# A change to a kernel

A Trainium2 kernel in Tile for eight cores. Each change is traced through the code before it is run; then its result is given, and at the end why.

## The inputs

From the reference program:

~~~python
D_MODEL = 1024
BATCH = 1
SEQ = 1024
DEPTH = 1
GRID_W = 64
CTX_LEN = 256
MIX_W = D_MODEL
F_GROUPS = 4
F_DIM = D_MODEL // 8
FOURIER_W = F_GROUPS * F_DIM
GDN_HEADS = 4
GDN_DK = D_MODEL // 8
GDN_DV = D_MODEL // 8
QK_W = GDN_HEADS * GDN_DK
V_W = GDN_HEADS * GDN_DV
IN_W = FOURIER_W + 2 * QK_W + 2 * V_W + 4 * GDN_HEADS
SHORT_CONV = 3
CHUNK = 64
D_FF = ((8 * D_MODEL // 3 + 127) // 128) * 128
EPS = 1e-6
kernel_name = "hybrid_fourier_gdn_convglu_dit"
_drawn_inputs = setup_float32
def setup_float32(seed: int = 0) -> dict:
    key = jax.random.key(0)
    ks = jax.random.split(key, 20)
    f32 = jnp.float32
    def nrm(k, shape, s):
        return jax.random.normal(k, shape, f32) * s
    L = DEPTH
    x = nrm(ks[0], (BATCH, SEQ, D_MODEL), 1.0)
    c = nrm(ks[1], (BATCH, D_MODEL), 1.0)
    ctx = nrm(ks[2], (BATCH, CTX_LEN, D_MODEL), 1.0)
    c_ctx = nrm(ks[3], (D_MODEL,), 1.0)
    w_ada = nrm(ks[4], (L, D_MODEL, 6 * D_MODEL), 0.5 * D_MODEL ** -0.5)
    b_ada = nrm(ks[5], (L, 6 * D_MODEL), 0.02)
    g_pre_mix = 1.0 + nrm(ks[6], (L, D_MODEL), 0.1)
    g_post_mix = 1.0 + nrm(ks[7], (L, D_MODEL), 0.1)
    g_pre_ffn = 1.0 + nrm(ks[8], (L, D_MODEL), 0.1)
    g_post_ffn = 1.0 + nrm(ks[9], (L, D_MODEL), 0.1)
    w_in = nrm(ks[10], (L, D_MODEL, IN_W), D_MODEL ** -0.5)
    w_qkv_conv = nrm(ks[11], (L, SHORT_CONV, 2 * QK_W + V_W), SHORT_CONV ** -0.5)
    a_log = jnp.log(jax.random.uniform(ks[12], (L, 2, GDN_HEADS), f32, minval=1.0, maxval=16.0))
    dt = jnp.exp(jax.random.uniform(ks[13], (L, 2, GDN_HEADS), f32,
                                    minval=math.log(1e-3), maxval=math.log(1e-1)))
    dt_bias = dt + jnp.log(-jnp.expm1(-dt))
    g_gdn = 1.0 + nrm(ks[14], (L, GDN_DV), 0.1)
    w_fourier = nrm(ks[15], (L, F_GROUPS, F_DIM, F_DIM), F_DIM ** -0.5)
    w_out = nrm(ks[16], (L, MIX_W, D_MODEL), MIX_W ** -0.5)
    w_up = nrm(ks[17], (L, D_MODEL, 2 * D_FF), D_MODEL ** -0.5)
    w_dwc = nrm(ks[18], (L, 3, 3, D_FF), 1.0 / 3.0)
    w_down = nrm(ks[19], (L, D_FF, D_MODEL), D_FF ** -0.5)
    return {"x": x, "c": c, "ctx": ctx, "c_ctx": c_ctx, "w_ada": w_ada, "b_ada": b_ada,
            "g_pre_mix": g_pre_mix, "g_post_mix": g_post_mix, "g_pre_ffn": g_pre_ffn,
            "g_post_ffn": g_post_ffn, "w_in": w_in, "w_qkv_conv": w_qkv_conv, "a_log": a_log,
            "dt_bias": dt_bias, "g_gdn": g_gdn, "w_fourier": w_fourier, "w_out": w_out,
            "w_up": w_up, "w_dwc": w_dwc, "w_down": w_down}
def setup_float32(seed=0):
    import zlib
    import numpy as np
    out = dict(_drawn_inputs(seed))
    spreads = {}
    factors = {'ctx': 19.384, 'c_ctx': 21.404, 'g_gdn': 2.798}
    for name, (base, spread) in spreads.items():
        noise = np.random.default_rng([zlib.crc32(name.encode()), seed]).standard_normal(out[name].shape)
        drawn = base * np.exp(spread * noise) if base else spread * noise
        out[name] = __import__('jax').numpy.asarray(drawn.astype(out[name].dtype))
    for name, factor in factors.items():
        out[name] = (out[name] * factor).astype(out[name].dtype)
    return out
def setup_inputs():
    return {k: jnp.asarray(v).astype(jnp.bfloat16) for k, v in setup_float32(0).items()}
~~~

## The kernel

This version passes the check below. Parts that the changes do not touch are left out, as marked.

~~~python
import numpy as np
import ml_dtypes
from concourse import mybir
import concourse.bass as bass
BF = mybir.dt.bfloat16
F32 = mybir.dt.float32
ACT = mybir.ActivationFunctionType
ALU = mybir.AluOpType
G = [list(range(8))]
NC = 10
CT = (128, 128, 96)
LEVELS = (2, 4, 8, 16, 32, 64)
# ... lines 13 to 22 left out
    ident = np.eye(128)
    anti = ident[::-1]
    perm = np.zeros((8, 128, 257))
# ... lines 26 to 28 left out
        perm[r, r, 256] = 1
# ... lines 30 to 37 left out
    maskadd = np.concatenate([np.where(q >= j, 0, big), np.where(q > j, 0, big)], axis=1)
# ... lines 39 to 43 left out
    cbf = np.concatenate([anti, cc, maskadd, m1] + lv, axis=1)
    sel = np.zeros((32, 10, 128), np.float32)
    for c in range(10):
        sel[[c, 10 + c, 20 + c], c] = 1
    triu = (j <= q).astype(np.float32)
    cf = np.concatenate([triu, np.ones((128, 128))], axis=1).astype(np.float32)
    return _bf(perm), _bf(cs.reshape(8, 128, 8 * 256)), _bf(cbf), np.ascontiguousarray(cf), _bf(sel.reshape(32, 1280))
def kernel(tc, ins, outs):
    nc = tc.nc
    pid = nc.partition_id()
    hh = pid // 2
    dd = pid % 2
    out = outs[0]
    x, ctx, w_in = ins["x"], ins["ctx"], ins["w_in"]
    perm_np, cs_np, cbf_np, cf_np, sel_np = _constants()
    perm_d = nc.inline_tensor(perm_np, name="perm_c")
    cs_d = nc.inline_tensor(cs_np, name="cs_c")
    cbf_d = nc.inline_tensor(cbf_np, name="cbf_c")
    cf_d = nc.inline_tensor(cf_np, name="cf_c")
    sel_d = nc.inline_tensor(sel_np, name="sel_c")
    mm = nc.tensor.matmul
    V, S, P = nc.vector, nc.scalar, nc.gpsimd
    ld = nc.sync.dma_start
    def T(pool, shape, dt=BF, name=None, tag="", bufs=None, offset=None):
        kw = {} if offset is None else {"offset": offset}
        return pool.tile(shape, dt, name=name, tag=tag or name, bufs=bufs, **kw)
    with tc.sbuf_pool(name="cp", bufs=1) as cp, tc.sbuf_pool(name="xp", bufs=1) as xp, \
            tc.sbuf_pool(name="hp", bufs=1) as hp, tc.sbuf_pool(name="wp", bufs=1) as wp, \
            tc.psum_pool(name="pp", bufs=8) as pp:
        def ps(name="ps"):
            return pp.tile([128, 512], F32, name=name, tag="ps")
        mod1 = T(cp, [128, 4], F32, "mod1")
        mod1_all = T(cp, [128, 8, 4], F32, "mod1_all")
# ... lines 77 to 81 left out
        u_all = T(cp, [128, 8, 512], BF, "u_all")
        osend = T(cp, [128, 8, 128], BF, "osend")
# ... lines 84 to 89 left out
        perm, ident = permt[:, 0:128], permt[:, 128:256]
        cbf = T(cp, [128, cbf_np.shape[1]], BF, "cbf")
        cf = T(cp, [128, 256], F32, "cf")
        sel = T(cp, [32, 10, 128], BF, "sel")
        anti = cbf[:, 0:128]
        ccos, csin = cbf[:, 128:256], cbf[:, 256:384]
        maskadd = cbf[:, 384:640]
        m1 = cbf[:, 640:768]
        lvm = [cbf[:, 768 + 64 * k:832 + 64 * k] for k in range(6)]
        triu, onesf = cf[:, 0:128], cf[:, 128:256]
        onesb = T(cp, [128, 128], BF, "onesb")
        sm = T(cp, [128, 16], F32, "sm")
# ... lines 102 to 104 left out
        mhalf, eps = sm[:, 0:1], sm[:, 1:2]
        with tc.collective(replica_groups=G, shared_outs=[t[:] for t in [mod1_all, modc_all, mod2_all, u_all, orecv] + h2_all], sems=12) as cc:
            sems = list(cc.sems)
            def allgather(dst, src):
                sem = sems.pop()
                n = cc.remote_dma_broadcast_einops(dst, src, remote_sem=sem, repeat="R p f -> S p R f")
                cc.wait_inc(sem, n, acquire=[dst])
            def alltoall(dst, src):
                sem = sems.pop()
                n = cc.remote_dma_broadcast_einops(dst, src, remote_sem=sem, rearrange="R p S f -> S p R f")
                cc.wait_inc(sem, n, acquire=[dst])
            c2r = T(cp, [128, 2, 8], BF, "c2r")
# ... lines 117 to 119 left out
            wada1 = T(cp, [128, 8, 256], BF, "wada1")
            ld(out=wada1[:], in_=ins["w_ada"][0][:, bass.ds(pid * 256, 256)].rearrange("(p k) n -> p k n", p=128))
            ld(out=permt[:], in_=perm_d[bass.ds(pid, 1)].rearrange("o p f -> (o p) f"))
            brow = T(cp, [24, 2, 128], BF, "brow")
            S.dma_start(out=brow[0:16, 0, :], in_=ins["b_ada"][0][0:2048].rearrange("(t p) -> t p", p=128))
            S.dma_start(out=brow[16:24, 0, :], in_=ins["g_pre_mix"][0].rearrange("(t p) -> t p", p=128))
            xt = [T(xp, [128, 1024], BF, f"xt{c}", offset=2048 * c) for c in range(NC)]
            def ldx(c):
                src, n, i = (ctx, 2, c) if c < 2 else (x, 8, c - 2)
                ld(out=xt[c][:], in_=src[0][bass.ds((dd * (n - 1 - 2 * i) + i) * 128, 128), :])
            wqkv = T(wp, [128, 8, 3, 128], BF, "wqkv", offset=0)
            for c in range(4):
                ldx(c)
            wab = T(cp, [128, 8, 2], BF, "wab")
            for t in range(2):
                P.dma_start(out=wab[:, :, t:t + 1], in_=w_in[0][:, bass.ds(dd * 4 + hh + (2560 + 8 * t), 1)].rearrange("(k p) n -> p k n", p=128))
            cw = T(cp, [128, 3, 3], BF, "cw")
            for j in range(3):
                P.dma_start(out=cw[:, :, j:j + 1], in_=ins["w_qkv_conv"][0][bass.ds(dd * (2 - 2 * j) + j, 1)].rearrange("o (t g p) -> p t (o g)", p=128, g=4)[:, :, bass.ds(hh, 1)])
            al = T(cp, [1, 2], BF, "al")
            P.dma_start(out=al[:, 0:1], in_=ins["a_log"][0])
# ... lines 141 to 191 stand in the diff
            ss = T(cp, [128, 16], F32, "ss")
            rs = T(cp, [128, 16], F32, "rs")
            junk = T(cp, [128, 1024], BF, "junk")
# ... lines 195 to 200 stand in the diff
            def sumsq(src, col, act):
                if act:
# ... lines 203 to 387 stand in the diff
            UW = T(cp, [128, NC, 2, 128], BF, "UW", tag="sq")
            Xl = [T(hp, [128, NC, 128], BF, f"X{i}", offset=2560 * i) for i in range(6)]
            MT = T(hp, [128, NC, 128], BF, "MT", offset=15360)
            RT = T(hp, [128, NC, 128], BF, "RT", offset=17920)
            TT = T(cp, [128, NC, 128], BF, "TT", tag="hTo")
            Tm = T(cp, [128, NC, 128], BF, "Tm")
# ... lines 394 to 417 stand in the diff
                if c < NC - 1:
                    pst = ps("pst")
                    mm(pst[:, 0:128], GA[:, c, 0, :], UW[:, c, 0, :], start=True, stop=c == 0)
                    if c:
                        mm(pst[:, 0:128], MT[:, c, :], Sp[:], start=False, stop=True)
                    Sn = T(cp, [128, 128], BF, "Sn", bufs=3)
                    V.tensor_copy(Sn[:], pst[:, 0:128])
                    state[0] = Sn
                if c >= 2:
                    po = ps("po")
# ... lines 428 to 434 stand in the diff
                    return t[:, b0:b0 + nb, :].rearrange("p c (b o s) -> p c b o s", o=2, s=s)[:, :, :, h, :]
                def col1(t, c, s, h):
                    return t[:, b0 + c, :].rearrange("p (b o s) -> p b o s", o=2, s=s)[:, :, h, :]
# ... lines 438 to 469 left out
                for c in range(b0, b0 + nb):
                    puw = ps("puw")
                    mm(puw[:, 0:256], TT[:, c, :], F[:, c, :, :], start=True, stop=True)
                    S.copy(UW[:, c, :, :], puw[:, 0:256].rearrange("p (a b) -> p a b", a=2))
                    yield
# ... lines 475 to 481 stand in the diff
                        scan(done[0])
                        done[0] += 1
                    yield
            yTf = T(cp, [128, 4, 128], BF, "yTf")
            yTd = T(cp, [128, 4, 128], BF, "yTd")
            bc = T(cp, [128, 2, 1024], BF, "bc")
            A2 = T(cp, [128, 8], F32, "A2")
# ... lines 489 to 506 stand in the diff
                m2 = T(cp, [2, 256], F32, "m2")
                V.tensor_tensor(m2[:], pm2[0:2, 0:256], b2[:], op=ALU.add)
                pgt = ps("pgt")
                mm(pgt[0:2, 0:256], permt[0:8, 256:257].broadcast_to([8, 2]), g8[:], start=True, stop=True)
# ... lines 511 to 533 stand in the diff
                V.scalar_tensor_tensor(A2[:], A2[:], 1.0, bcol[:, 1, 16:24], op0=ALU.add, op1=ALU.mult)
                yield
                for r in range(4):
                    pbc = ps("pbc")
                    mm(pbc[:], onesb[0:1, :], mod2_all[0:1, 2 * r:2 * r + 2, :], start=True, stop=True)
# ... lines 539 to 559 left out
            for n in range(2):
                for k in range(4):
                    mm(pys[n][:], yTf[:, k, :], wout[k][:, n * 512:(n + 1) * 512], start=k == 0, stop=False)
            po2 = ps("po2")
            ov = orecv[:].rearrange("p (h d) e -> p h d e", d=2)
# ... lines 565 to 570 stand in the diff
                if h % 2 == 0:
                    S.activation(junk[:, sl], po2[:, sl], ACT.Square, accum_out=oss[:, h:h + 1])
                else:
                    V.tensor_tensor(osb[:, sl], po2[:, sl], zs[:, sl], op=ALU.mult)
            for h in (1, 3, 0, 2):
                sl = slice(h * 128, (h + 1) * 128)
                if h % 2 == 1:
                    S.activation(junk[:, sl], po2[:, sl], ACT.Square, accum_out=oss[:, h:h + 1])
                else:
                    V.tensor_tensor(osb[:, sl], po2[:, sl], zs[:, sl], op=ALU.mult)
# ... lines 581 to 587 stand in the diff
                    S.activation(Po[:], ident, ACT.Copy, scale=oss[:, 4 + h:5 + h])
                mm(pot[:, h * 128:(h + 1) * 128], osb[:, h * 128:(h + 1) * 128], Po[:], start=True, stop=True)
            S.copy(yTd[:, 0:2, :], pot[:, 0:256].rearrange("p (h t) -> p h t", h=2))
            V.tensor_copy(yTd[:, 2:4, :], pot[:, 256:512].rearrange("p (h t) -> p h t", h=2))
            x2 = T(cp, [128, 1024], F32, "x2", tag="kq")
# ... lines 593 to 616 left out
            for hf in range(2):
                pt = ps("pt")
# ... lines 619 to 687 left out
~~~

## The check

Each version is built for the chip and then run in the instruction-level simulator with its race detector on. The run must end, and the outputs must be finite and agree with the reference within bounds. A version can fail by a data race, a semaphore race, a deadlock, NaN or inf, wrong values, a read of memory that it has not written, or a refusal by the build. The simulator fills memory that was never written with NaN and refuses most reads of bytes that still belong to an earlier tile. Tile gives a tile its slot at its first write; tiles of one tag take their slots in the order in which the code first writes them, while other ready work may be reordered; a deadlock over slots is found when the kernel is built. The race detector takes semaphore waits and drains, with what follows from them, as order. Queue order serves between TensorE's matmuls and transposes, except in the row-tile case below; on another engine it does not order a compute instruction's write after an earlier compute instruction's read, whatever the distance. It also counts as data races, when nothing orders them, two engines on one PSUM bank and 32-partition quadrant, reads included; two matmuls from different row tiles of one tiling mode into one bank and quadrant; and two Pool instructions in which different Q7 cores both read or both write the same 16 partitions, the cores being counted from each operand's start partition. A wait on an engine's compute instruction covers its earlier compute instructions. Most reads of SBUF or PSUM bytes last written under another tensor's name are refused, padding included.

## Change 1, to the kernel above

~~~diff
--- before.py
+++ after.py
@@ -141,51 +141,36 @@
             P.dma_start(out=al[:, 1:2], in_=ins["dt_bias"][0])
             ce = T(cp, [128, 2, 8], F32, "ce")
             c2 = T(cp, [128, 8, 2], BF, "c2")
-            S.activation(ce[:], c2r[:], ACT.Exp, scale=-1.0)
-            V.tensor_scalar(ce[:], ce[:], 1.0, None, op0=ALU.add)
-            V.reciprocal(ce[:], ce[:])
-            V.tensor_tensor(c2[:].rearrange("p k s -> p s k"), c2r[:], ce[:], op=ALU.mult)
-            pm = ps("pm")
-            for j in range(2):
-                for k in range(8):
-                    mm(pm[:, 2 * j:2 * j + 2], wada1[:, k, j * 128:(j + 1) * 128], c2[:, k, :], start=k == 0, stop=k == 7)
-            V.tensor_copy(mod1[:], pm[:, 0:4])
-            allgather(mod1_all[:], mod1[:])
-            V.tensor_copy(wqkv[0:1, 0, 0, 0:1], mod1[0:1, 0:1])
-            for t in range(3):
-                ld(out=wqkv[:, :, t, :], in_=w_in[0][:, bass.ds(hh * 128 + 512 * (t + 1), 128)].rearrange("(k p) n -> p k n", p=128))
-            for c in range(4, NC):
-                ldx(c)
-            ld(out=cf[:], in_=cf_d[:])
-            ld(out=cbf[:], in_=cbf_d[:])
             xo = T(cp, [128, 1024], BF, "xo")
-            ld(out=xo[:], in_=x[0][bass.ds(pid * 128, 128), :])
             wu = T(wp, [128, 8, 512], BF, "wu", offset=18432)
-            ld(out=wu[:], in_=w_in[0][:, 0:512].rearrange("(k p) n -> p k n", p=128))
             wz = T(wp, [128, 8, 512], BF, "wz", offset=26624)
-            ld(out=wz[:], in_=w_in[0][:, 2048:2560].rearrange("(k p) n -> p k n", p=128))
-            ld(out=sel[:], in_=sel_d[:].rearrange("p (c t) -> p c t", c=10))
-            wadac = T(wp, [128, 8, 256], BF, "wadac", offset=43008)
-            ld(out=wadac[:], in_=ins["w_ada"][0][:, bass.ds(pid * 256 + 3072, 256)].rearrange("(p k) n -> p k n", p=128))
             cst = T(cp, [128, 8, 256], BF, "cst")
-            ld(out=cst[:], in_=cs_d[bass.ds(pid, 1)].rearrange("o p (r n) -> (o p) r n", r=8))
             wf = T(cp, [128, 4, 128], BF, "wf")
-            ld(out=wf[:], in_=ins["w_fourier"][0].rearrange("g m d -> m g d"))
-            ld(out=brow[0:16, 1, :], in_=ins["b_ada"][0][3072:5120].rearrange("(t p) -> t p", p=128))
-            ld(out=brow[16:24, 1, :], in_=ins["g_pre_ffn"][0].rearrange("(t p) -> t p", p=128))
             g8 = T(cp, [8, 256], BF, "g8")
-            ld(out=g8[0:4, :], in_=ins["g_post_mix"][0].rearrange("(t n) -> t n", t=4))
-            ld(out=g8[4:8, :], in_=ins["g_post_ffn"][0].rearrange("(t n) -> t n", t=4))
             b2 = T(cp, [2, 256], BF, "b2")
-            ld(out=b2[:], in_=ins["b_ada"][0:1, bass.ds((pid // 4) * 2048 + pid * 256 + 2048, 256)].broadcast_to([2, 256]))
             gg = T(cp, [128, 128], BF, "gg")
-            ld(out=gg[:], in_=ins["g_gdn"][0:1, :].broadcast_to([128, 128]))
             dwr = T(cp, [9, 352], BF, "dwr")
-            ld(out=dwr[:], in_=ins["w_dwc"][0].rearrange("a b n -> (a b) n"))
+            def more_loads():
+                for t in range(3):
+                    ld(out=wqkv[:, :, t, :], in_=w_in[0][:, bass.ds(hh * 128 + 512 * (t + 1), 128)].rearrange("(k p) n -> p k n", p=128))
+                for c in range(4, NC):
+                    ldx(c)
+                ld(out=cf[:], in_=cf_d[:])
+                ld(out=cbf[:], in_=cbf_d[:])
+                ld(out=xo[:], in_=x[0][bass.ds(pid * 128, 128), :])
+                ld(out=wu[:], in_=w_in[0][:, 0:512].rearrange("(k p) n -> p k n", p=128))
+                ld(out=wz[:], in_=w_in[0][:, 2048:2560].rearrange("(k p) n -> p k n", p=128))
+                ld(out=sel[:], in_=sel_d[:].rearrange("p (c t) -> p c t", c=10))
+                ld(out=cst[:], in_=cs_d[bass.ds(pid, 1)].rearrange("o p (r n) -> (o p) r n", r=8))
+                ld(out=wf[:], in_=ins["w_fourier"][0].rearrange("g m d -> m g d"))
+                ld(out=brow[0:16, 1, :], in_=ins["b_ada"][0][3072:5120].rearrange("(t p) -> t p", p=128))
+                ld(out=brow[16:24, 1, :], in_=ins["g_pre_ffn"][0].rearrange("(t p) -> t p", p=128))
+                ld(out=g8[0:4, :], in_=ins["g_post_mix"][0].rearrange("(t n) -> t n", t=4))
+                ld(out=g8[4:8, :], in_=ins["g_post_ffn"][0].rearrange("(t n) -> t n", t=4))
+                ld(out=b2[:], in_=ins["b_ada"][0:1, bass.ds((pid // 4) * 2048 + pid * 256 + 2048, 256)].broadcast_to([2, 256]))
+                ld(out=gg[:], in_=ins["g_gdn"][0:1, :].broadcast_to([128, 128]))
+                ld(out=dwr[:], in_=ins["w_dwc"][0].rearrange("a b n -> (a b) n"))
             bcol = T(cp, [128, 2, 24], F32, "bcol")
-            pb = ps("pb")
-            mm(pb[:, 0:24], brow[:, 0, :], ident[0:24, 0:24], start=True, stop=True)
-            V.tensor_copy(bcol[:, 0, :], pb[:, 0:24])
             A1 = T(cp, [128, 8, 2], F32, "A1")
             B1 = T(cp, [128, 8, 2], F32, "B1")
             B1b = T(cp, [128, 8, 2], BF, "B1b")
@@ -195,6 +180,17 @@
             junk2 = T(cp, [128, 1024], BF, "junk2")
             hT = T(hp, [128, 8, NC * 128], BF, "hT", offset=0)
             hTo = T(cp, [128, 8, 128], BF, "hTo")
+            ws = [T(wp, [128, 8, 384], BF, f"ws{s}", offset=6144 * (s + 1)) for s in range(2)]
+            wabs = T(cp, [128, 2, 8, 2], BF, "wabs")
+            bias = T(cp, [128, 12], F32, "bias")
+            nega = T(cp, [128, 1], F32, "nega")
+            rawp = T(wp, [128, 3, 1284], BF, "rawp", offset=34816)
+            cdg = T(cp, [128, 9, 128], BF, "cdg", tag="QD")
+            cwf = T(cp, [128, 3, 3], F32, "cwf")
+            kq = T(cp, [128, NC, 2, 128], BF, "kq")
+            vT = T(cp, [128, NC, 128], BF, "vT")
+            ET = T(wp, [128, NC, 256], BF, "ET", offset=43008)
+            chunks = ((0, 256, 1), (256, 512, 259), (768, 512, 771))
             def rstd(dst, src, n, w):
                 V.tensor_scalar(dst, src, 1.0 / n, 1e-6, op0=ALU.mult, op1=ALU.add)
                 P.tensor_tensor(dst, dst, mhalf.broadcast_to([128, w]), op=ALU.pow)
@@ -203,185 +199,262 @@
                     S.activation(junk[:], src, ACT.Square, accum_out=ss[:, col:col + 1])
                 else:
                     V.scalar_tensor_tensor(junk2[:], src, 1.0, src, op0=ALU.mult, op1=ALU.mult, accum_out=ss[:, col:col + 1])
-            def norm_pair(c):
-                sumsq(xt[c][:], c, True)
-                sumsq(xt[c + 1][:], c + 1, False)
+            def rst(c):
                 rstd(rs[:, c:c + 2], ss[:, c:c + 2], 1024, 2)
-                for e in (c, c + 1):
-                    Pd = T(cp, [128, 128], BF, "Pd", bufs=3)
-                    V.tensor_scalar(Pd[:], perm, rs[:, e:e + 1], None, op0=ALU.mult)
-                    for k0 in (0, 4):
-                        pt = ps("pt")
-                        for k in range(4):
-                            mm(pt[:, k * 128:(k + 1) * 128], xt[e][:, (k0 + k) * 128:(k0 + k + 1) * 128], Pd[:], start=True, stop=True)
-                        dst = hT[:, k0:k0 + 4, e * 128:(e + 1) * 128]
-                        srcv = pt[:].rearrange("p (k t) -> p k t", k=4)
-                        (V.tensor_copy if k0 == 0 else S.copy)(dst, srcv)
-            norm_pair(0)
-            m1v = mod1_all[:].rearrange("p r (j s) -> p (r j) s", s=2)
-            for s in range(2):
-                V.tensor_tensor(B1[:, :, s], m1v[:, 0:8, s], bcol[:, 0, 0:8], op=ALU.add)
-                V.tensor_tensor(A1[:, :, s], m1v[:, 8:16, s], bcol[:, 0, 8:16], op=ALU.add)
-                V.scalar_tensor_tensor(A1[:, :, s], A1[:, :, s], 1.0, bcol[:, 0, 16:24], op0=ALU.add, op1=ALU.mult)
-            V.tensor_copy(B1b[:], B1[:])
-            ws = [T(wp, [128, 8, 384], BF, f"ws{s}", offset=6144 * (s + 1)) for s in range(2)]
-            norm_pair(2)
-            def scale_weights(s):
-                for k in range(8):
+            def diag(c):
+                Pd = T(cp, [128, 128], BF, "Pd", bufs=3)
+                V.tensor_scalar(Pd[:], perm, rs[:, c:c + 1], None, op0=ALU.mult)
+                return Pd
+            def turn(c, Pd):
+                for k0 in (0, 4):
+                    pt = ps("pt")
+                    for k in range(4):
+                        mm(pt[:, k * 128:(k + 1) * 128], xt[c][:, (k0 + k) * 128:(k0 + k + 1) * 128], Pd[:], start=True, stop=True)
+                    dst = hT[:, k0:k0 + 4, c * 128:(c + 1) * 128]
+                    srcv = pt[:].rearrange("p (k t) -> p k t", k=4)
+                    (V.tensor_copy if k0 == 0 else S.copy)(dst, srcv)
+            def scale_weights(s, ks):
+                for k in ks:
                     V.tensor_scalar(ws[s][:, k, :], wqkv[:, k, :, :].rearrange("p t n -> p (t n)"), A1[:, k, s:s + 1], None, op0=ALU.mult)
-            scale_weights(1)
-            wabs = T(cp, [128, 2, 8, 2], BF, "wabs")
-            for s in range(2):
-                V.tensor_tensor(wabs[:, s, :, :], wab[:], A1[:, :, s:s + 1].broadcast_to([128, 8, 2]), op=ALU.mult)
-            pbi = ps("pbi")
-            for t in range(3):
-                for k in range(8):
-                    mm(pbi[:, 2 * t:2 * t + 2], wqkv[:, k, t, :], B1b[:, k, :], start=k == 0, stop=k == 7)
-            pbb = ps("pbb")
-            for s in range(2):
-                for k in range(8):
-                    mm(pbb[:, 2 * s:2 + 2 * s], B1b[:, k, s:s + 1].broadcast_to([128, 128]), wab[:, k, :], start=k == 0, stop=k == 7)
-            pal = ps("pal")
-            mm(pal[:, 0:2], onesb[0:1, :], al[:], start=True, stop=True)
-            bias = T(cp, [128, 12], F32, "bias")
-            V.tensor_copy(bias[:, 10:12], pal[:, 0:2])
-            V.tensor_copy(bias[:, 0:6], pbi[:, 0:6])
-            V.tensor_copy(bias[:, 6:10], pbb[:, 0:4])
-            for s in range(2):
-                V.tensor_tensor(bias[:, 7 + 2 * s:8 + 2 * s], bias[:, 7 + 2 * s:8 + 2 * s], bias[:, 11:12], op=ALU.add)
-            nega = T(cp, [128, 1], F32, "nega")
-            S.activation(nega[:], bias[:, 10:11], ACT.Exp)
-            rawp = T(wp, [128, 3, 1284], BF, "rawp", offset=34816)
-            for col in (0, 257, 258, 1283):
-                V.memset(rawp[:, :, col:col + 1], 0.0)
-            cdg = T(cp, [128, 9, 128], BF, "cdg", tag="QD")
-            kq = T(cp, [128, NC, 2, 128], BF, "kq")
-            vT = T(cp, [128, NC, 128], BF, "vT")
-            chunks = ((0, 256, 1), (256, 512, 259), (768, 512, 771))
-            def project(ci):
+            def project(ci, t):
                 t0, n, r0 = chunks[ci]
                 s = 1 if ci == 0 else 0
+                pr = ps("pr")
+                for k in range(8):
+                    mm(pr[:, 0:n], ws[s][:, k, t * 128:(t + 1) * 128], hT[:, k, t0:t0 + n], start=k == 0, stop=k == 7)
+                return pr
+            def keep(ci, t, pr):
+                t0, n, r0 = chunks[ci]
+                s = 1 if ci == 0 else 0
+                if t == 1:
+                    V.tensor_scalar(rawp[:, t, r0:r0 + n], pr[:, 0:n], bias[:, 2 * t + s:2 * t + s + 1], None, op0=ALU.add)
+                else:
+                    S.activation(rawp[:, t, r0:r0 + n], pr[:, 0:n], ACT.Identity, bias=bias[:, 2 * t + s:2 * t + s + 1])
+            ET_ = mybir.EngineType
+            with tc.manual_schedule(engines={ET_.PE, ET_.Activation, ET_.DVE}):
+                for col in (0, 257, 258, 1283):
+                    V.memset(rawp[:, :, col:col + 1], 0.0)
+                S.activation(ce[:], c2r[:], ACT.Exp, scale=-1.0)
+                V.tensor_scalar(ce[:], ce[:], 1.0, None, op0=ALU.add)
+                V.reciprocal(ce[:], ce[:])
+                V.tensor_tensor(c2[:].rearrange("p k s -> p s k"), c2r[:], ce[:], op=ALU.mult)
+                pm = ps("pm")
+                for j in range(2):
+                    for k in range(8):
+                        mm(pm[:, 2 * j:2 * j + 2], wada1[:, k, j * 128:(j + 1) * 128], c2[:, k, :], start=k == 0, stop=k == 7)
+                V.tensor_copy(mod1[:], pm[:, 0:4])
+                V.tensor_copy(wqkv[0:1, 0, 0, 0:1], mod1[0:1, 0:1])
+                allgather(mod1_all[:], mod1[:])
+                more_loads()
+                sumsq(xt[0][:], 0, True)
+                pb = ps("pb")
+                mm(pb[:, 0:24], brow[:, 0, :], ident[0:24, 0:24], start=True, stop=True)
+                V.tensor_copy(bcol[:, 0, :], pb[:, 0:24])
+                sumsq(xt[1][:], 1, False)
+                rst(0)
+                sumsq(xt[2][:], 2, True)
+                sumsq(xt[3][:], 3, False)
+                rst(2)
+                d0, d1 = diag(0), diag(1)
+                turn(0, d0)
+                turn(1, d1)
+                m1v = mod1_all[:].rearrange("p r (j s) -> p (r j) s", s=2)
+                bv = lambda a: bcol[:, 0, a:a + 8].unsqueeze(2).broadcast_to([128, 8, 2])
+                V.tensor_tensor(B1[:], m1v[:, 0:8, :], bv(0), op=ALU.add)
+                V.tensor_tensor(A1[:], m1v[:, 8:16, :], bv(8), op=ALU.add)
+                V.scalar_tensor_tensor(A1[:], A1[:], 1.0, bv(16), op0=ALU.add, op1=ALU.mult)
+                V.tensor_copy(B1b[:], B1[:])
+                d2, d3 = diag(2), diag(3)
+                turn(2, d2)
+                turn(3, d3)
+                for s in range(2):
+                    V.tensor_tensor(wabs[:, s, :, :], wab[:], A1[:, :, s:s + 1].broadcast_to([128, 8, 2]), op=ALU.mult)
+                scale_weights(1, range(8))
+                pbi = ps("pbi")
                 for t in range(3):
-                    pr = ps("pr")
                     for k in range(8):
-                        mm(pr[:, 0:n], ws[s][:, k, t * 128:(t + 1) * 128], hT[:, k, t0:t0 + n], start=k == 0, stop=k == 7)
-                    if t == 1:
-                        V.tensor_scalar(rawp[:, t, r0:r0 + n], pr[:, 0:n], bias[:, 2 * t + s:2 * t + s + 1], None, op0=ALU.add)
-                    else:
-                        S.activation(rawp[:, t, r0:r0 + n], pr[:, 0:n], ACT.Identity, bias=bias[:, 2 * t + s:2 * t + s + 1])
+                        mm(pbi[:, 2 * t:2 * t + 2], wqkv[:, k, t, :], B1b[:, k, :], start=k == 0, stop=k == 7)
+                pbb = ps("pbb")
+                for s in range(2):
+                    for k in range(8):
+                        mm(pbb[:, 2 * s:2 + 2 * s], B1b[:, k, s:s + 1].broadcast_to([128, 128]), wab[:, k, :], start=k == 0, stop=k == 7)
+                pal = ps("pal")
+                mm(pal[:, 0:2], onesb[0:1, :], al[:], start=True, stop=True)
+                V.tensor_copy(bias[:, 10:12], pal[:, 0:2])
+                V.tensor_copy(bias[:, 0:6], pbi[:, 0:6])
+                V.tensor_copy(bias[:, 6:10], pbb[:, 0:4])
+                V.tensor_tensor(bias[:, 6:10].rearrange("p (s t) -> p s t", t=2)[:, :, 1], bias[:, 6:10].rearrange("p (s t) -> p s t", t=2)[:, :, 1], bias[:, 11:12].broadcast_to([128, 2]), op=ALU.add)
+                sumsq(xt[4][:], 4, True)
+                S.activation(nega[:], bias[:, 10:11], ACT.Exp)
+                sumsq(xt[5][:], 5, True)
+                p00 = project(0, 1)
+                scale_weights(0, range(4))
+                rst(4)
+                scale_weights(0, range(4, 8))
+                p01 = project(0, 0)
+                keep(0, 1, p00)
+                d4, d5 = diag(4), diag(5)
+                sumsq(xt[7][:], 7, False)
+                sumsq(xt[6][:], 6, True)
+                keep(0, 0, p01)
+                rst(6)
+                turn(4, d4)
+                p02 = project(0, 2)
+                turn(5, d5)
+                keep(0, 2, p02)
+                sumsq(xt[8][:], 8, True)
+                sumsq(xt[9][:], 9, False)
+                rst(8)
+                d6, d7 = diag(6), diag(7)
+                p10 = project(1, 1)
+                turn(6, d6)
+                turn(7, d7)
+                keep(1, 1, p10)
+                p11 = project(1, 0)
+                d8, d9 = diag(8), diag(9)
+                turn(8, d8)
+                turn(9, d9)
+                keep(1, 0, p11)
+                p12 = project(1, 2)
+                pab = ps("pab")
+                for c in range(NC):
+                    for k in range(8):
+                        mm(pab[:, 2 * c:2 * c + 2], hT[:, k, c * 128:(c + 1) * 128], wabs[:, int(c < 2), k, :], start=k == 0, stop=k == 7)
+                keep(1, 2, p12)
+                y = T(cp, [128, 2, NC], F32, "y")
+                abv = pab[:, 0:20].rearrange("p (c w) -> p w c", w=2)
+                V.tensor_tensor(y[:, :, 0:2], abv[:, :, 0:2], bias[:, 8:10].unsqueeze(2).broadcast_to([128, 2, 2]), op=ALU.add)
+                V.tensor_tensor(y[:, :, 2:NC], abv[:, :, 2:NC], bias[:, 6:8].unsqueeze(2).broadcast_to([128, 2, 8]), op=ALU.add)
+                ya = T(cp, [128, 2, NC], F32, "ya")
+                S.activation(ya[:, 1, :], y[:, 1, :], ACT.Abs)
+                S.activation(ya[:, 0, :], y[:, 0, :], ACT.Exp, scale=-1.0)
+                S.activation(ya[:, 1, :], ya[:, 1, :], ACT.Exp, scale=-1.0)
+                S.activation(ya[:, 1, :], ya[:, 1, :], ACT.Ln, bias=1.0)
+                beta = T(cp, [128, NC], F32, "beta")
+                V.tensor_scalar(beta[:], ya[:, 0, :], 1.0, None, op0=ALU.add)
+                V.reciprocal(beta[:], beta[:])
+                V.tensor_copy(cwf[:], cw[:])
+                for t in range(3):
+                    for j in range(3):
+                        V.tensor_scalar(cdg[:, 3 * t + j, :], ident, cwf[:, t, j:j + 1], None, op0=ALU.mult)
+                p20 = project(2, 1)
+                V.scalar_tensor_tensor(ya[:, 1, :], y[:, 1, :], 0.0, ya[:, 1, :], op0=ALU.max, op1=ALU.add)
+                gv = T(cp, [128, NC], F32, "gv")
+                V.tensor_scalar(gv[:], ya[:, 1, :], nega[:], -1.0, op0=ALU.mult, op1=ALU.mult)
+                S.activation(sm[:, 4:5], ya[:, 1, 0:1], ACT.Exp)
+                keep(2, 1, p20)
+                p21 = project(2, 0)
+                pgc = ps("pgc")
+                mm(pgc[:, 0:NC], triu, gv[:], start=True, stop=True)
+                mm(pgc[:, 16:16 + NC], onesf, gv[:], start=True, stop=True)
+                gc = T(cp, [128, 2, 16], F32, "gc")
+                V.tensor_copy(gc[:, :, 0:NC], pgc[:, 0:32].rearrange("p (a b) -> p a b", a=2)[:, :, 0:NC])
+                gcc, gl = gc[:, 0, 0:NC], gc[:, 1, 0:NC]
+                Rs = T(cp, [128, 3, NC], BF, "Rs")
+                R1 = T(cp, [128, NC], F32, "R1")
+                V.tensor_copy(Rs[:, 0, :], gcc)
+                V.tensor_tensor(R1[:], gcc, Rs[:, 0, :], op=ALU.subtract)
+                V.tensor_copy(Rs[:, 1, :], R1[:])
+                V.tensor_tensor(R1[:], R1[:], Rs[:, 1, :], op=ALU.subtract)
+                V.tensor_copy(Rs[:, 2, :], R1[:])
+                p22 = project(2, 2)
+                keep(2, 0, p21)
+                prw = ps("prw")
+                prb = prw[:].bitcast(BF)
+                nc.tensor.transpose(prb[0:30, 0:128], Rs[:].rearrange("p s c -> p (s c)"), ident)
+                Rr = T(cp, [30, 128], BF, "Rr")
+                V.tensor_copy(Rr[:], prb[0:30, 0:128])
+                cj = T(cp, [128, NC], F32, "cj")
+                V.tensor_scalar(cj[:], gcc, -1.0, None, op0=ALU.mult)
+                ex = T(cp, [128, 3, NC], F32, "ex")
+                V.tensor_copy(ex[:, 0, :], gcc)
+                V.tensor_tensor(ex[:, 1, :], gl, gcc, op=ALU.subtract)
+                V.tensor_copy(ex[:, 2, :], gl)
+                keep(2, 2, p22)
+                S.activation(ex[:], ex[:], ACT.Exp)
+                V.tensor_scalar(ex[:, 0, :], ex[:, 0, :], -1.0, None, op0=ALU.mult)
+            sumsq(xo[:], 10, False)
+            rstd(rs[:, 10:11], ss[:, 10:11], 1024, 1)
+            eqT = T(xp, [128, NC, 128], BF, "eqT", offset=16384)
+            def decays(c):
+                pe = ps("pe")
+                mm(pe[:, 0:384], sel[0:30, c, :], Rr[:].unsqueeze(1).broadcast_to([30, 3, 128]), start=True, stop=False)
+                mm(pe[:, 0:256], ident, maskadd, start=False, stop=True)
+                S.activation(ET[:, c, :], pe[:, 0:256], ACT.Exp, bias=cj[:, c:c + 1])
+                S.activation(eqT[:, c, :], pe[:, 256:384], ACT.Exp)
+            sse = T(cp, [128, NC, 2], F32, "sse")
+            prt = T(cp, [128, NC, 2], F32, "prt")
+            cb = T(cp, [128, NC], F32, "cb")
+            kd = T(cp, [128, NC], F32, "kd")
+            V.memset(sm[:, 6:7], -0.5)
+            V.memset(sm[:, 7:8], 0.5)
+            expo = sm[:, 6:8]
+            sq = T(cp, [128, NC, 2, 128], BF, "sq")
+            def silu2(dst, src, tag, view=lambda a: a):
+                th = T(cp, [128, 512], F32, "th", tag=tag)
+                n = src.shape[-1]
+                S.activation(th[:, 0:n], src, ACT.Tanh, scale=0.5)
+                V.scalar_tensor_tensor(dst, view(th[:, 0:n]), 1.0, view(src), op0=ALU.add, op1=ALU.mult)
             def conv(ci):
                 t0, n, r0 = chunks[ci]
+                c0, c1 = t0 // 128, (t0 + n) // 128
                 for t in (1, 0, 2):
                     pc = ps("pc")
                     for j in range(3):
                         mm(pc[:, 0:n], cdg[:, 3 * t + j, :], rawp[:, t, r0 - 1 + j:r0 - 1 + j + n], start=j == 0, stop=j == 2)
-                    c0, c1 = t0 // 128, (t0 + n) // 128
                     dst = vT[:, c0:c1, :] if t == 2 else kq[:, c0:c1, t, :]
-                    S.activation(dst, pc[:, 0:n].rearrange("p (c t) -> p c t", t=128), ACT.Silu)
-            project(0)
-            scale_weights(0)
-            norm_pair(4)
-            project(1)
-            cwf = T(cp, [128, 3, 3], F32, "cwf")
-            V.tensor_copy(cwf[:], cw[:])
-            for t in range(3):
-                for j in range(3):
-                    V.tensor_scalar(cdg[:, 3 * t + j, :], ident, cwf[:, t, j:j + 1], None, op0=ALU.mult)
-            norm_pair(6)
-            norm_pair(8)
-            pab = ps("pab")
-            for c in range(NC):
-                for k in range(8):
-                    mm(pab[:, 2 * c:2 * c + 2], hT[:, k, c * 128:(c + 1) * 128], wabs[:, int(c < 2), k, :], start=k == 0, stop=k == 7)
-            project(2)
-            sumsq(xo[:], 10, False)
-            rstd(rs[:, 10:11], ss[:, 10:11], 1024, 1)
+                    silu2(dst, pc[:, 0:n], ("junk", "junk2")[(t + ci) % 2], lambda a: a.rearrange("p (c t) -> p c t", t=128))
+                V.tensor_tensor(sq[:, c0:c1], kq[:, c0:c1], kq[:, c0:c1], op=ALU.mult)
+            def norms(ci):
+                t0, n, r0 = chunks[ci]
+                c0, c1 = t0 // 128, (t0 + n) // 128
+                pg = ps("pg")
+                for c in range(c0, c1):
+                    for w in range(2):
+                        mm(pg[:, 2 * (c - c0) + w:2 * (c - c0) + w + 1], sq[:, c, w, :], onesb[:, 0:1], start=True, stop=True)
+                pgv = pg[:, 0:2 * (c1 - c0)].rearrange("p (c w) -> p c w", w=2)
+                V.tensor_scalar(sse[:, c0:c1, 1], pgv[:, :, 1], 0.25, 1e-6, op0=ALU.mult, op1=ALU.add)
+                V.tensor_scalar(sse[:, c0:c1, 0], pgv[:, :, 0], 128.0, 512e-6, op0=ALU.mult, op1=ALU.add)
+                V.reciprocal(cb[:, c0:c1], sse[:, c0:c1, 1])
+                V.scalar_tensor_tensor(cb[:, c0:c1], cb[:, c0:c1], 0.25, beta[:, c0:c1], op0=ALU.mult, op1=ALU.mult)
+                V.tensor_tensor(kd[:, c0:c1], ex[:, 1, c0:c1], cb[:, c0:c1], op=ALU.mult)
+                P.tensor_tensor(prt[:, c0:c1, :], sse[:, c0:c1, :], expo.unsqueeze(1).broadcast_to([128, c1 - c0, 2]), op=ALU.pow)
+            conv(0)
+            for c in range(4):
+                decays(c)
+            conv(1)
+            norms(0)
+            conv(2)
+            norms(1)
+            for c in range(4, NC):
+                decays(c)
+            norms(2)
             Pdo = T(cp, [128, 128], BF, "Pd", bufs=3)
             V.tensor_scalar(Pdo[:], ident, rs[:, 10:11], None, op0=ALU.mult)
-            y = T(cp, [128, 2, NC], F32, "y")
-            abv = pab[:, 0:20].rearrange("p (c w) -> p w c", w=2)
-            V.tensor_tensor(y[:, :, 0:2], abv[:, :, 0:2], bias[:, 8:10].unsqueeze(2).broadcast_to([128, 2, 2]), op=ALU.add)
-            V.tensor_tensor(y[:, :, 2:NC], abv[:, :, 2:NC], bias[:, 6:8].unsqueeze(2).broadcast_to([128, 2, 8]), op=ALU.add)
-            ya = T(cp, [128, 2, NC], F32, "ya")
-            S.activation(ya[:], y[:], ACT.Abs)
-            S.activation(ya[:], ya[:], ACT.Exp, scale=-1.0)
-            S.activation(ya[:], ya[:], ACT.Ln, bias=1.0)
-            lnb = T(cp, [128, NC], F32, "lnb")
-            V.scalar_tensor_tensor(lnb[:], y[:, 0, :], 0.0, ya[:, 0, :], op0=ALU.min, op1=ALU.subtract)
-            V.scalar_tensor_tensor(ya[:, 1, :], y[:, 1, :], 0.0, ya[:, 1, :], op0=ALU.max, op1=ALU.add)
-            gv = T(cp, [128, NC], F32, "gv")
-            V.tensor_scalar(gv[:], ya[:, 1, :], nega[:], -1.0, op0=ALU.mult, op1=ALU.mult)
-            ex = T(cp, [128, 4, NC], F32, "ex")
-            pgc = ps("pgc")
-            mm(pgc[:, 0:NC], triu, gv[:], start=True, stop=True)
-            mm(pgc[:, 16:16 + NC], onesf, gv[:], start=True, stop=True)
-            gc = T(cp, [128, 2, 16], F32, "gc")
-            V.tensor_copy(gc[:, :, 0:NC], pgc[:, 0:32].rearrange("p (a b) -> p a b", a=2)[:, :, 0:NC])
-            gcc, gl = gc[:, 0, 0:NC], gc[:, 1, 0:NC]
-            R0 = T(cp, [128, 2, NC], F32, "R0")
-            V.tensor_scalar(R0[:, 0, :], gcc, float(-0.5 * np.log(128.0)), None, op0=ALU.add)
-            V.tensor_tensor(R0[:, 1, :], gcc, lnb[:], op=ALU.add)
             for k0 in (0, 4):
                 pt = ps("pt")
                 for k in range(4):
                     mm(pt[:, k * 128:(k + 1) * 128], xo[:, (k0 + k) * 128:(k0 + k + 1) * 128], Pdo[:], start=True, stop=True)
                 for k in range(4):
                     V.tensor_scalar(hTo[:, k0 + k, :], pt[:, k * 128:(k + 1) * 128], A1[:, k0 + k, 0:1], B1[:, k0 + k, 0:1], op0=ALU.mult, op1=ALU.add)
-            conv(0)
-            conv(1)
-            conv(2)
-            sq = T(cp, [128, NC, 2, 128], BF, "sq")
-            pg = ps("pg")
-            for c0, c1 in ((0, 6), (6, 10)):
-                V.tensor_tensor(sq[:, c0:c1], kq[:, c0:c1], kq[:, c0:c1], op=ALU.mult)
-                for c in range(c0, c1):
-                    for w in range(2):
-                        mm(pg[:, 2 * c + w:2 * c + w + 1], sq[:, c, w, :], onesb[:, 0:1], start=True, stop=True)
-            zs = T(cp, [128, 512], BF, "zs")
-            pz = ps("pz")
-            for k in range(8):
-                mm(pz[:], hTo[:, k, :], wz[:, k, :], start=k == 0, stop=k == 7)
-            S.activation(zs[:], pz[:], ACT.Silu)
             pu = ps("pu")
             for k in range(8):
                 mm(pu[:], hTo[:, k, :], wu[:, k, :], start=k == 0, stop=k == 7)
             V.tensor_copy(u_my[:], pu[:])
             allgather(u_all[:], u_my[:])
+            zs = T(cp, [128, 512], BF, "zs")
+            pz = ps("pz")
+            for k in range(8):
+                mm(pz[:], hTo[:, k, :], wz[:, k, :], start=k == 0, stop=k == 7)
+            silu2(zs[:], pz[:], "junk")
+            wadac = T(cp, [128, 8, 256], BF, "wadac", tag="wada1")
+            ld(out=wadac[:], in_=ins["w_ada"][0][:, bass.ds(pid * 256 + 3072, 256)].rearrange("(p k) n -> p k n", p=128))
             wout = [T(xp, [128, 1024], BF, f"wout{k}", offset=2048 * k) for k in range(8)]
             for k in range(8):
                 ld(out=wout[k][:], in_=ins["w_out"][0][k * 128:(k + 1) * 128, :])
             wup = T(cp, [128, 2, 8, 352], BF, "wup")
             for t in (1, 0):
                 ld(out=wup[:, t], in_=ins["w_up"][0][:, bass.ds(pid * 352 + 2816 * t, 352)].rearrange("(k p) n -> p k n", p=128))
-            wadar = T(cp, [128, 8, 256], BF, "wadar", tag="wada1")
-            ld(out=wadar[:], in_=ins["w_ada"][0][:, bass.ds((pid // 4) * 2048 + pid * 256 + 2048, 256)].rearrange("(p k) n -> p k n", p=128))
-            lnr = T(cp, [128, NC, 2], F32, "lnr")
-            S.activation(lnr[:], pg[:, 0:20].rearrange("p (c w) -> p c w", w=2), ACT.Ln, bias=eps)
-            R = T(cp, [128, 2, NC], F32, "R")
-            V.scalar_tensor_tensor(R[:], lnr[:].rearrange("p c w -> p w c"), -0.5, R0[:], op0=ALU.mult, op1=ALU.add)
-            Rs = T(cp, [128, 2, 3, NC], BF, "Rs")
-            R1 = T(cp, [128, 2, NC], F32, "R1")
-            V.tensor_copy(Rs[:, :, 0, :], R[:])
-            V.tensor_tensor(R1[:], R[:], Rs[:, :, 0, :], op=ALU.subtract)
-            V.tensor_copy(Rs[:, :, 1, :], R1[:])
-            V.tensor_tensor(R1[:], R1[:], Rs[:, :, 1, :], op=ALU.subtract)
-            V.tensor_copy(Rs[:, :, 2, :], R1[:])
-            prw = ps("prw")
-            prb = prw[:].bitcast(BF)
-            for w in range(2):
-                nc.tensor.transpose(prb[0:30, w * 128:(w + 1) * 128], Rs[:, w, :, :].rearrange("p s c -> p (s c)"), ident)
-            Rr = T(cp, [30, 3, 128], BF, "Rr")
-            V.tensor_copy(Rr[:, 0:2, :], prb[0:30, 0:256].rearrange("p (w t) -> p w t", w=2))
-            V.tensor_copy(Rr[:, 2, :], prb[0:30, 0:128])
-            cj = T(cp, [128, NC], F32, "cj")
-            V.scalar_tensor_tensor(cj[:], lnr[:, :, 1], -0.5, gcc, op0=ALU.mult, op1=ALU.subtract)
-            V.tensor_tensor(R1[:, 0, :], cj[:], gl, op=ALU.add)
-            V.tensor_copy(ex[:, 0, :], lnb[:])
-            V.tensor_copy(ex[:, 1, :], R[:, 1, :])
-            V.tensor_copy(ex[:, 2, :], R1[:, 0, :])
-            V.tensor_copy(ex[:, 3, :], gl)
-            S.activation(ex[:], ex[:], ACT.Exp)
-            V.tensor_scalar(ex[:, 1, :], ex[:, 1, :], -1.0, None, op0=ALU.mult)
             GA = T(cp, [128, NC, 3, 128], BF, "GA")
             F = T(cp, [128, NC, 2, 128], BF, "F")
             QD = T(cp, [128, NC, 128], BF, "QD")
@@ -394,24 +467,17 @@
             for i in range(6):
                 P.memset(Xl[i][:], 0.0)
             def prep(c):
-                pe = ps("pe")
-                mm(pe[:, 0:384], sel[0:30, c, :], Rr[:].rearrange("p w t -> p (w t)"), start=True, stop=False)
-                mm(pe[:, 0:256], ident, maskadd, start=False, stop=True)
-                E = T(cp, [128, 256], BF, "E", bufs=3)
-                eq = T(cp, [128, 128], BF, "eq", bufs=3)
-                S.activation(E[:], pe[:, 0:256], ACT.Exp, bias=cj[:, c:c + 1])
                 pk = ps("pk")
                 mm(pk[:, 0:256], kq[:, c, 1, :], kq[:, c, :, :], start=True, stop=True)
-                V.tensor_tensor(GA[:, c, 1:3, :], pk[:, 0:256].rearrange("p (a b) -> p a b", a=2), E[:].rearrange("p (a b) -> p a b", a=2), op=ALU.mult)
-                S.activation(eq[:], pe[:, 256:384], ACT.Exp)
-                P.tensor_tensor(QD[:, c, :], kq[:, c, 0, :], eq[:], op=ALU.mult)
+                V.scalar_tensor_tensor(GA[:, c, 1:3, :], pk[:, 0:256].rearrange("p (a b) -> p a b", a=2), cb[:, c:c + 1], ET[:, c, :].rearrange("p (a b) -> p a b", a=2), op0=ALU.mult, op1=ALU.mult)
+                P.tensor_tensor(QD[:, c, :], kq[:, c, 0, :], eqT[:, c, :], op=ALU.mult)
                 pkt = ps("pkt")
                 pkb = pkt[:].bitcast(BF)
                 nc.tensor.transpose(pkb[:, 0:128], kq[:, c, 1, :], ident)
                 nc.tensor.transpose(pkb[:, 128:256], vT[:, c, :], ident)
-                S.activation(F[:, c, 0, :], pkb[:, 128:256], ACT.Copy, scale=ex[:, 0, c:c + 1])
-                V.tensor_scalar(F[:, c, 1, :], pkb[:, 0:128], ex[:, 1, c:c + 1], None, op0=ALU.mult)
-                S.activation(GA[:, c, 0, :], pkb[:, 0:128], ACT.Copy, scale=ex[:, 2, c:c + 1])
+                S.activation(F[:, c, 0, :], pkb[:, 128:256], ACT.Copy, scale=prt[:, c, 1:2])
+                V.tensor_scalar(F[:, c, 1, :], pkb[:, 0:128], ex[:, 0, c:c + 1], None, op0=ALU.mult)
+                S.activation(GA[:, c, 0, :], pkb[:, 0:128], ACT.Copy, scale=kd[:, c:c + 1])
             state, ready, done = [None], set(), [0]
             def scan(c):
                 Sp = state[0]
@@ -428,7 +494,7 @@
                     mm(po[:, 0:128], GA[:, c, 1, :], UW[:, c, 0, :], start=True, stop=False)
                     mm(po[:, 0:128], RT[:, c, :], Sp[:], start=False, stop=True)
                     i = c - 2
-                    S.copy(osend[:, bass.ds(dd * (7 - 2 * i) + i, 1), :], po[:, 0:128].unsqueeze(1))
+                    S.activation(osend[:, bass.ds(dd * (7 - 2 * i) + i, 1), :], po[:, 0:128].unsqueeze(1), ACT.Copy, scale=prt[:, c, 0:1])
             def batch(b0, nb):
                 flat = lambda t: t[:, b0:b0 + nb, :].rearrange("p c t -> p (c t)")
                 def cols(t, s, h):
@@ -475,7 +541,7 @@
                     pw = ps("pw")
                     mm(pw[:, 0:256], UW[:, c, 1, :], GA[:, c, 0:2, :], start=True, stop=False)
                     mm(pw[:, 128:256], ident, QD[:, c, :], start=False, stop=True)
-                    V.scalar_tensor_tensor(MT[:, c, :], ident, ex[:, 3, c:c + 1], pw[:, 0:128], op0=ALU.mult, op1=ALU.add)
+                    V.scalar_tensor_tensor(MT[:, c, :], ident, ex[:, 2, c:c + 1], pw[:, 0:128], op0=ALU.mult, op1=ALU.add)
                     S.copy(RT[:, c, :], pw[:, 128:256])
                     ready.add(c)
                     while done[0] in ready:
@@ -489,18 +555,37 @@
             B2 = T(cp, [128, 8], F32, "B2")
             AB = T(cp, [128, 2, 512], BF, "AB", tag="junk2")
             def filler():
-                V.tensor_tensor(zs[:].rearrange("p (h e) -> p h e", h=4), zs[:].rearrange("p (h e) -> p h e", h=4), gg[:].unsqueeze(1).broadcast_to([128, 4, 128]), op=ALU.mult)
+                V.scalar_tensor_tensor(zs[:].rearrange("p (h e) -> p h e", h=4), zs[:].rearrange("p (h e) -> p h e", h=4), 0.5, gg[:].unsqueeze(1).broadcast_to([128, 4, 128]), op0=ALU.mult, op1=ALU.mult)
                 pmc = ps("pmc")
                 for j in range(2):
                     for k in range(8):
                         mm(pmc[:, j:j + 1], wadac[:, k, j * 128:(j + 1) * 128], c2[:, k, 0:1], start=k == 0, stop=k == 7)
                 V.tensor_copy(modc[:], pmc[:, 0:2])
                 allgather(modc_all[:], modc[:])
+                wadar = T(cp, [128, 8, 256], BF, "wadar", tag="wada1")
+                ld(out=wadar[:], in_=ins["w_ada"][0][:, bass.ds((pid // 4) * 2048 + pid * 256 + 2048, 256)].rearrange("(p k) n -> p k n", p=128))
                 yield
                 pb2 = ps("pb2")
                 mm(pb2[:, 0:24], brow[:, 1, :], ident[0:24, 0:24], start=True, stop=True)
                 V.tensor_copy(bcol[:, 1, :], pb2[:, 0:24])
                 yield
+                for t, tab in ((0, ccos), (1, csin)):
+                    pf = ps("pf")
+                    mm(pf[:], tab, wf[:].rearrange("m g d -> m (g d)"), start=True, stop=True)
+                    S.copy(AB[:, t, :], pf[:])
+                    yield
+                for gi in range(4):
+                    pl = ps("pl")
+                    for r in range(8):
+                        mm(pl[:, 0:256], u_all[:, r, gi * 128:(gi + 1) * 128], cst[:, r, :], start=r == 0, stop=r == 7)
+                    cl = T(cp, [128, 256], BF, "cl", bufs=2)
+                    V.tensor_copy(cl[:], pl[:, 0:256])
+                    yield
+                    py = ps("py")
+                    mm(py[:, 0:128], AB[:, 0, gi * 128:(gi + 1) * 128], cl[:, 0:128], start=True, stop=False)
+                    mm(py[:, 0:128], AB[:, 1, gi * 128:(gi + 1) * 128], cl[:, 128:256], start=False, stop=True)
+                    V.tensor_copy(yTf[:, gi, :], py[:, 0:128])
+                    yield
                 pm2 = ps("pm2")
                 for k in range(8):
                     mm(pm2[0:2, 0:256], c2[:, k, 0:1].broadcast_to([128, 2]), wadar[:, k, :], start=k == 0, stop=k == 7)
@@ -511,23 +596,6 @@
                 V.tensor_tensor(mod2[:], m2[:], pgt[0:2, 0:256], op=ALU.mult)
                 allgather(mod2_all[:], mod2[:])
                 yield
-                for t, tab in ((0, ccos), (1, csin)):
-                    pf = ps("pf")
-                    mm(pf[:], tab, wf[:].rearrange("m g d -> m (g d)"), start=True, stop=True)
-                    S.copy(AB[:, t, :], pf[:])
-                    yield
-                for gi in range(4):
-                    pl = ps("pl")
-                    for r in range(8):
-                        mm(pl[:, 0:256], u_all[:, r, gi * 128:(gi + 1) * 128], cst[:, r, :], start=r == 0, stop=r == 7)
-                    cl = T(cp, [128, 256], BF, "cl", bufs=2)
-                    V.tensor_copy(cl[:], pl[:, 0:256])
-                    yield
-                    py = ps("py")
-                    mm(py[:, 0:128], AB[:, 0, gi * 128:(gi + 1) * 128], cl[:, 0:128], start=True, stop=False)
-                    mm(py[:, 0:128], AB[:, 1, gi * 128:(gi + 1) * 128], cl[:, 128:256], start=False, stop=True)
-                    V.tensor_copy(yTf[:, gi, :], py[:, 0:128])
-                    yield
                 mcv = modc_all[:].rearrange("p r j -> p (r j)")
                 V.tensor_tensor(B2[:], mcv[:, 0:8], bcol[:, 1, 0:8], op=ALU.add)
                 V.tensor_tensor(A2[:], mcv[:, 8:16], bcol[:, 1, 8:16], op=ALU.add)
@@ -565,6 +633,7 @@
             mm(po2[:], ident, ov[:, :, 0, :], start=True, stop=False)
             mm(po2[:], anti, ov[:, :, 1, :], start=False, stop=True)
             oss = T(cp, [128, 8], F32, "oss")
+            junk = T(cp, [128, 1024], BF, "junkb", tag="junk")
             osb = T(cp, [128, 512], BF, "osb", tag="u_my")
             for h in range(4):
                 sl = slice(h * 128, (h + 1) * 128)
@@ -581,7 +650,7 @@
             rstd(oss[:, 4:8], oss[:, 0:4], 128, 4)
             pot = ps("pot")
             for h in range(4):
-                Po = T(cp, [128, 128], BF, f"Po{h}", tag="E" if h < 2 else "eq", bufs=3)
+                Po = T(cp, [128, 128], BF, f"Po{h}", tag="Pd", bufs=3)
                 if h % 2 == 0:
                     V.tensor_scalar(Po[:], ident, oss[:, 4 + h:5 + h], None, op0=ALU.mult)
                 else:
~~~

### Trace

1. Hunks in order.
 - Loads move into `more_loads()`. The `wqkv[0:1]` copy now precedes the first allgather. `wadac` leaves `wp` offset 43008.
 - New early tiles: `ET` (`wp` 43008), `rawp`, `kq`, `vT`.
 - `norm_pair` splits into `rst`, `diag` and `turn`; `project` splits off `keep`. A `manual_schedule` block covers PE, Activation and DVE.
 - The Ln-based norms become `sse`, `prt`, `cb`, `kd`. `eqT` sits at `xp` 16384. Silu becomes `silu2`, with `th` in tags junk/junk2.
 - `wadac` and `wadar` share tag `wada1`.
 - `prep`, `scan` and the `MT` line take the new scales.
 - In `filler`, `zs` gains 0.5 and the mod2 part moves later.
 - `junkb` takes tag junk; `Po` takes tag Pd.

2. Does the fixed engine order close a cycle? Each producer must precede its consumer in the text. `project(0, 1)` reads `hT` tokens 0–255, from `turn(0)` and `turn(1)`, and `ws[1]`, from `scale_weights(1, range(8))`; all are above it. `project(1, 1)` reads tokens 256–767, tiles 2 to 5; `turn(4)` and `turn(5)` are above, and both halves of `scale_weights(0, ...)` are too. `project(2, 1)` reads tiles 6 to 9, and `turn(9)` is above. `pab` comes after all turns. DVE's `A1` waits for the gather, whose source `mod1` is written earlier. Every edge points backwards in the text, so no cycle forms.

3. Pd slots (3): d0 to s0, d1 to s1, d2 to s2. d3 takes s0, free once `turn(0)`, written above it, has run. d4 and d5 take s1 and s2, after turns 1 and 2. d6 takes s0 after `turn(3)`; d7 takes s1 after `turn(4)`; d8 takes s2 after `turn(5)`; d9 takes s0 after `turn(6)`. Each release lies above its claim. `Pdo` and `Po0..3` go on rotating: `Po3` needs the slot of `Po0`, whose `mm` into `pot` stands in an earlier trip.

4. PSUM slots (8): at the crowded place `p12`, `pab`, `p11` and a few `pt` tiles are open, and every reader stands in program order soon after its writer. `p00` is kept after `p01` is issued, so two are open there. The tag does not run dry.

5. Norm statistics: `rst(4)` needs `ss` columns 4 and 5; both `sumsq` calls precede it. `rst(6)` follows 7 and 6, and `rst(8)` follows 8 and 9. The Pool `pow` lies between `tensor_scalar` and `diag` through `rs`, and Tile tracks that. Column 10 is written by `sumsq(xo[:], 10, False)`. No column is read unwritten.

6. Space and overlap. `ET` is 10·256·2 = 5120 bytes, 43008 to 48128; `rawp` ends at 34816 + 7704 = 42520, so they are disjoint. `eqT` is 2560 bytes, 16384 to 18944, over `xt[8]` and `xt[9]`; their last reads, `turn(8)` and `turn(9)`, precede `decays`. The eight `wout` tiles end at 16384. `cp` loses `E` (1536) and `eq` (768), and `wp` does not grow by `ET`'s end at 48128, since its last `wdn` tile ends at 49152.

7. Could a retired `junk` be touched after `th` takes the slot? The printed uses of the first `junk` end at `sumsq(xt[8][:], 8, True)`, and `junk2` ends at the `xo` sum, both before `conv(0)`. Each `th` is 512·4 = 2048 bytes, the slot size, written by Tanh and read by the next vector instruction. `AB` takes junk2 later; `junkb` is a fresh tile written by Square. Printed order holds; unprinted uses between cannot be judged.

8. `wada1` tag: `wada1` is last read by `pm`, `wadac` by `pmc`, and the `wadar` load stands after that in `filler`, before `pm2` reads it. Its semaphore waits come from Tile.

9. Do the values survive? With `silu2`, q, k and v are doubled. `sse[..,1]` = 0.25·sum + 1e-6, which is the true |k|² plus eps. `cb` = 0.25·beta/sse, so `GA[..,2]` is 4kk·0.25·beta_j/|k_j|². The earlier form had beta_q·rk_q·rk_j (rk = 1/|k|); moving the factor to j is a diagonal change of variable, U_q = beta_q·rk_q·Ũ_q. It demands a right side v/rk and −k·exp(gc): `F[..,0]` is 2v times sse^0.5, and `F[..,1]` is 2k times `ex[:,0]` = −exp(gc). So both halves of UW come out doubled together.

10. State: `GA[..,0]` = 2k·exp(gl−gc)·0.25·beta·rk² = half of what Ũ wants, times the doubled UW: exact. `MT` uses `ex[:, 2]`, now exp(gl), matching the reduction from four rows to three.

11. Output: attention is kq·beta·rk² times 2Ũ; the state part has `QD` = 2q·exp(gc). Both carry factor 2. `prt[..,0]` = (128·4·(|q|²+1e-6))^−0.5 = rq/(2·sqrt 128), where rq = 1/|q|. `expo` holds −0.5 in column 6 and 0.5 in column 7, in the order of w. The scale is per partition, and `po` has the query on partitions. `zs` is doubled by `silu2` and halved in `filler`. The algebra agrees.

12. `Rs` is [128,3,10], giving 30 rows in (s c) order; `sel` has rows c, 10+c, 20+c. `Rr` broadcast three times fills `pe[:, 0:384]`: 384 fp32 are 1536 bytes, in one bank. `decays` then adds `maskadd` to 0:256 only.

13. Is inf possible in beta? `exp(-y)` overflows only below about −88. The enlarged context gives y a spread near 10, so extremes are near 45. `sm[:, 4:5]`, the exponential of a softplus, stays finite likewise. tanh + 1 reaches 0 without trouble.

14. Operand legality: the `GA` vector operation takes one PSUM tensor (`pk`) and `ET` from SBUF. `silu2` reads `th` from SBUF and `src` from PSUM; the Trainium skill's PSUM page allows one PSUM tensor input, and there is one. Pool touches only `kq`, `eqT`, `sse` and `prt`, all in SBUF.

15. The `bias` view (s t) at t=1 is columns 7 and 9, as before. `pgv` columns are local to each `pg`. `rawp` pads 0, 257, 258 and 1283 bracket the data. Each is written before `conv`.

16. Forecast: no fault was followed to a failure. The riskiest new access is `eqT` over `xt[8]`/`xt[9]`, closed by `turn(9, d9)` standing before `decays`, with Tile's release order. Remaining doubt lies in collective waits traced inside the manual block and in bf16 error under the changed scaling. A pass is the likelier result.

Verdict before the run: it passes the check (chance of passing: 75 in 100).

### Result

The version passed the check.

## Why change 1 passed

A near version deadlocked:

~~~text
concourse.bass_interp.DeadlockException: Deadlock detected!
Tile wadar_1100 (needed by I-1101, InstDMACopy from kernel.py::566) is waiting for a slot of tag 'wada1' of pool 'cp' (bufs=1); all of that tag's slots are held by wadac_932.
Tile th_738 (needed by I-739, InstActivation from kernel.py::394) is waiting for a slot of tag 'junk' of pool 'cp' (bufs=1); all of that tag's slots are held by junk_194.
Tile QD_955 (needed by I-1002, InstTensorTensor from kernel.py::473) is waiting for a slot of tag 'QD' (without tag= or offset=, a tile's tag is its name) of pool 'cp' (bufs=1); all of that tag's slots are held by cdg_204.
[cut]
~~~

From that version to this one:

~~~diff
--- before.py
+++ after.py
@@ -374,4 +374,6 @@
                 S.activation(ex[:], ex[:], ACT.Exp)
                 V.tensor_scalar(ex[:, 0, :], ex[:, 0, :], -1.0, None, op0=ALU.mult)
+            sumsq(xo[:], 10, False)
+            rstd(rs[:, 10:11], ss[:, 10:11], 1024, 1)
             eqT = T(xp, [128, NC, 128], BF, "eqT", offset=16384)
             def decays(c):
@@ -428,6 +430,4 @@
                 decays(c)
             norms(2)
-            sumsq(xo[:], 10, False)
-            rstd(rs[:, 10:11], ss[:, 10:11], 1024, 1)
             Pdo = T(cp, [128, 128], BF, "Pd", bufs=3)
             V.tensor_scalar(Pdo[:], ident, rs[:, 10:11], None, op0=ALU.mult)
@@ -634,4 +634,5 @@
             mm(po2[:], anti, ov[:, :, 1, :], start=False, stop=True)
             oss = T(cp, [128, 8], F32, "oss")
+            junk = T(cp, [128, 1024], BF, "junkb", tag="junk")
             osb = T(cp, [128, 512], BF, "osb", tag="u_my")
             for h in range(4):
~~~

The easiest place to break is the slot of tag `junk`. `silu2` now puts its `th` tile there, while the output stage still squares `po2` into `junk[:, sl]`. With one slot, a tile gives it up only after all its accessors; this is the settled Tile release rule.

In the passing version, the line `junk = T(cp, [128, 1024], BF, "junkb", tag="junk")` gives the output stage its own tile. The first `junk` then ends at `sumsq(xt[8][:], 8, True)`, before `conv(0)`. `th` takes the slot, and `junkb` follows after the last `th`.

The near version lacked that line, and the message shows "Tile th_738" waiting for tag 'junk', "held by junk_194". The late Square kept `junk_194` alive. Its input `po2` needs `orecv`, which depends on the convolutions, which need `th`: a cycle. `QD_955` waiting on `cdg_204` follows, since `cdg` is read by `conv`. `wadar_1100` waiting on `wadac_932` is likely a consequence too.

Before change 1 no printed tile shared tag `junk`, so the late use of the old tile was harmless. The deadlock was found at build, so no program reached a chip.

The trace in hindsight. The forecast was right. Step 7 decided it: the first `junk` ends before `conv(0)` and "`junkb` is a fresh tile". The near run supports this, since its message names tag 'junk' held by `junk_194`. The two versions also differ in the place of `sumsq(xo[:], 10, False)`, which now ends the first `junk2` before `conv(0)`. That sum needs only `xo`, not `th`, and as ready work it may be reordered, so its old place closes no cycle by itself; no run separates the two differences.

Step 14 is false in "Pool touches only `kq`, `eqT`, `sse` and `prt`": Pool also works on `rs`, `oss`, `mhalf` and `expo`, writes `QD` and clears `Xl`, all in SBUF. Step 16 misjudged the risk in naming `eqT` "the riskiest new access": the near version broke at the `junk` slot.

Step 4's "The tag does not run dry" had no full count, and step 13's spread "near 10" and "near 45" were guesses. The pass shows that the slots sufficed at the build, and that in the simulator no inf stopped the run and the collective waits in the manual block held; it does not measure those spreads.

To carry over. When a change lets new tiles share the tag of an old scratch tile with one slot, find the old tile's last use anywhere in the kernel. If it depends on work that needs the new tile, the build deadlocks as long as both share that one slot; giving that use its own later tile, as here, breaks the cycle.
